# A change to a kernel

A Trainium2 kernel in Tile. Each change is traced through the code before it is run; then its result is given, and at the end why.

## The inputs

From the reference program:

~~~python
D_MODEL = 1024
BATCH = 1
SEQ = 256
DEPTH = 2
DEC_BATCH = 8
DEC_SEQ = 8
PAST_LEN = 2048
PAGE_SIZE = 128
N_META = 16
GLA_HEADS = 4
GLA_DK = D_MODEL // 2 // GLA_HEADS
GLA_DV = D_MODEL // GLA_HEADS
GLA_KEY = GLA_HEADS * GLA_DK
GLA_VAL = GLA_HEADS * GLA_DV
GATE_RANK = 16
GATE_TAU = 16.0
CHUNK = 64
CONV_CH = D_MODEL
CONV_WIDTH = 31
D_FF = 2816
EPS = 1e-6
SPLITS = (GLA_KEY, GLA_KEY, GLA_VAL, GLA_VAL, GATE_RANK, 2 * CONV_CH, D_MODEL, D_MODEL)
D_IN = GLA_KEY * 2 + GLA_VAL * 2 + GATE_RANK + 2 * CONV_CH + 2 * D_MODEL
kernel_name = "gla_conformer_conv_macaron_decode_step"
_first_inputs = setup_inputs
_narrow_inputs = setup_inputs
~~~

The reference program's inputs, by name, type and shape:

~~~text
x_prompt: float32 [1, 256, 1024]
x_sample: float32 [8, 8, 1024]
state_gla: float32 [2, 8, 4, 128, 256]
cache_conv: float32 [2, 8, 30, 1024]
meta_tokens: float32 [16, 1024]
norm_ffn1: float32 [2, 1024]
w_ffn1_gate: float32 [2, 1024, 2816]
w_ffn1_up: float32 [2, 1024, 2816]
w_ffn1_down: float32 [2, 2816, 1024]
norm_mix: float32 [2, 1024]
w_in: float32 [2, 1024, 7184]
w_decay_up: float32 [2, 16, 512]
b_decay: float32 [2, 512]
gla_norm: float32 [2, 1024]
w_dw: float32 [2, 31, 1024]
b_dw: float32 [2, 1024]
conv_norm: float32 [2, 1024]
w_pw: float32 [2, 1024, 1024]
w_out: float32 [2, 1024, 1024]
norm_ffn2: float32 [2, 1024]
w_ffn2_gate: float32 [2, 1024, 2816]
w_ffn2_up: float32 [2, 1024, 2816]
w_ffn2_down: float32 [2, 2816, 1024]
norm_final: float32 [1024]
~~~

## The kernel

This version passes the check below.

~~~python
from contextlib import ExitStack
import numpy as np
import concourse.bass as bass
import concourse.tile as tile
from concourse import mybir
from concourse._compat import with_exitstack
F32 = mybir.dt.float32
F32R = mybir.dt.float32r
U32 = mybir.dt.uint32
AF = mybir.ActivationFunctionType
ALU = mybir.AluOpType
D = 1024
KB = D // 128
DEPTH = 2
META = 16
SEQ = 256
NS = 8
LS = 8
NSAMP = NS * LS
T = SEQ + NSAMP + META
TY = SEQ + NSAMP
TP = 384
PROMPT = META + SEQ
FF = 2816
FB = FF // 128
HEADS = 4
DK = 128
DV = 256
RANK = 16
TAPS = 31
HIST = TAPS - 1
EPS = 1e-6
TAU = 16.0
UP = HIST + PROMPT
US = HIST + LS
UW = UP + NS * US
CHUNK = 128
HALF = CHUNK // 2
NCH = SEQ // CHUNK
O_Q, O_K, O_V, O_G, O_LR = 0, 512, 1024, 2048, 3072
O_A = O_LR + RANK
O_GA = O_A + D
O_MA = O_GA + D
O_MB = O_MA + D
V_F1, V_MIX, V_GLA, V_CN, V_F2, V_BDW = 0, 16, 32, 48, 64, 80
V_FIN = 96
V_DW = 104
NV = V_DW + DEPTH * KB * TAPS
C_ID = 0
C_SEQ = 128
C_PLACE = C_SEQ + NS
TAIL = NSAMP + META
N_CUM = 2 * CHUNK + 2 * TAIL
NC_CONST = C_PLACE + NSAMP
V_WIDTH = (352, 344, 344)
V_OFF = (0, 336, 680)
def weight_plan():
    plan = []
    for l in range(DEPTH):
        plan += [("gu", l, 1, i) for i in range(2 * FB)]
        plan += [("dn", l, 1, i) for i in range(4 * KB)]
        plan += [("glu", l, 0, i) for i in range(6)]
        plan += [("v", l, O_V, i) for i in range(12)]
        plan += [("glu", l, 0, i) for i in range(6, 2 * KB)]
        plan += [("in", l, O_Q, i) for i in range(4)]
        plan += [("in", l, O_K, i) for i in range(4)]
        plan += [("in", l, O_G, i) for i in range(8)]
        plan += [("in", l, O_MA, i) for i in range(8)]
        plan += [("in", l, O_MB, i) for i in range(8)]
        plan += [("pw", l, 0, i) for i in range(8)]
        plan += [("out", l, 0, i) for i in range(8)]
        plan += [("gu", l, 2, i) for i in range(2 * FB)]
        plan += [("dn", l, 2, i) for i in range(4 * KB)]
    return plan
DN_CUT = (0, 6, 11, 17, 22)
def piece_shape(kind, i):
    if kind == "dn":
        return DN_CUT[i % 4 + 1] - DN_CUT[i % 4], 128
    if kind == "v":
        return KB // 4, V_WIDTH[i // 4]
    return KB, 128
class Clocked:
    def __init__(self, eng, add):
        self.eng = eng
        self.add = add
    def __getattr__(self, name):
        fn = getattr(self.eng, name)
        def call(*args, **kw):
            out = kw["out"] if "out" in kw else args[0]
            n = 1
            for x in out.shape[1:]:
                n *= x
            self.add(n * {"reciprocal": 6.25}.get(name, 1.04) + 110.0)
            return fn(*args, **kw)
        return call
@with_exitstack
def trunk_kernel(ctx, tc, wts, x_in, vecs, consts, cumw, masks, wdecay, cache, state,
                 y_out, sp_out, ss_out, u_out):
    nc = tc.nc
    PE, ACT, POOL, SP = nc.tensor, nc.scalar, nc.gpsimd, nc.sync
    clock = {"pe": 0.0, "dve": 0.0}
    def dve_time(t):
        clock["dve"] += t
    DVE = Clocked(nc.vector, dve_time)
    def mm(out, a, b, start, stop, lanes=1):
        n = 1
        for x in b.shape[1:]:
            n *= x
        clock["pe"] += (n / 2.4 + 2.5) * (4 if b.dtype == F32 else 1) / lanes
        PE.matmul(out, a, b, start=start, stop=stop)
    cst = ctx.enter_context(tc.tile_pool(name="cst", bufs=1))
    wpool = ctx.enter_context(tc.tile_pool(name="wts", bufs=2))
    tmp = ctx.enter_context(tc.tile_pool(name="tmp", bufs=2))
    psum = ctx.enter_context(tc.tile_pool(name="psum", bufs=4, space=bass.MemoryType.PSUM))
    h = cst.tile([128, KB, T], F32, name="h")
    xh = cst.tile([128, KB, TP], F32R, name="xh")
    xl = cst.tile([128, KB, TP], F32R, name="xl")
    u = cst.tile([128, KB, UW], F32, name="u")
    vec = cst.tile([128, NV], F32, name="vec")
    con = cst.tile([128, NC_CONST], F32, name="con")
    msk = cst.tile([128, 3 * 128], U32, name="msk")
    ones_d = cst.tile([128, 128], F32, name="ones_d")
    ones_v = cst.tile([128, 128], F32, name="ones_v")
    eps = cst.tile([128, 1], F32, name="eps")
    one = cst.tile([128, 1], F32, name="one")
    scratch = cst.tile([128, 1], F32, name="scratch")
    probs = [cst.tile([128, 3, 128], F32, name=f"probs{i}") for i in range(2)]
    ident = con[:, C_ID:C_ID + 128]
    seqm = con[:, C_SEQ:C_SEQ + NS]
    place = con[:, C_PLACE:C_PLACE + NSAMP]
    def vcol(base, l, b, n=KB):
        return vec[:, base + l * n + b:base + l * n + b + 1]
    def bank(name, tag="mm", bufs=4):
        return psum.tile([128, 512], F32, tag=tag, name=name, bufs=bufs)
    def row(name, bufs=2, dt=F32):
        return tmp.tile([128, T], dt, tag=name, name=name, bufs=bufs)
    def grp(g):
        return slice(g * 128, (g + 1) * 128)
    class Weights:
        RAW = 4
        SPLIT = 5
        LEAD = 3
        def __init__(self):
            self.plan = weight_plan()
            self.raw = {}
            self.hl = {}
            self.loaded = 0
            self.split_to = 0
            self.at = -1
            self.off = [0]
            for kind, _, _, i in self.plan:
                nk, nw = piece_shape(kind, i)
                self.off.append(self.off[-1] + 128 * nk * nw)
        def load(self, upto):
            while self.loaded <= min(upto, len(self.plan) - 1):
                i = self.loaded
                nk, nw = piece_shape(self.plan[i][0], self.plan[i][3])
                t = wpool.tile([128, 1024], F32, tag="raw", name=f"raw{i}", bufs=self.RAW)
                src = wts[self.off[i]:self.off[i + 1]].rearrange("(p c) -> p c", p=128)
                for cs in self.parts(i, nk * nw):
                    SP.dma_start(t[:, cs], src[:, cs])
                self.raw[i] = t
                self.loaded += 1
        def parts(self, i, n):
            return (slice(0, n // 2), slice(n // 2, n)) if i == 0 else (slice(0, n),)
        def split(self, upto):
            while self.split_to <= min(upto, len(self.plan) - 1):
                i = self.split_to
                kind, _, off, piece = self.plan[i]
                nk, nw = piece_shape(kind, piece)
                self.load(i)
                raw = self.raw.pop(i)[:, :nk * nw]
                wh = wpool.tile([128, 1024], F32R, tag="wh", name=f"wh{i}", bufs=self.SPLIT)
                wl = wpool.tile([128, 1024], F32R, tag="wl", name=f"wl{i}", bufs=self.SPLIT)
                late = kind in ("gu", "dn", "out") or (kind == "pw" and piece < 3) or (off == O_MB and piece > 5)
                eng = DVE if late else POOL
                for cs in self.parts(i, nk * nw):
                    ACT.copy(wh[:, cs], raw[:, cs])
                    eng.tensor_tensor(out=wl[:, cs], in0=raw[:, cs], in1=wh[:, cs].bitcast(F32), op=ALU.subtract)
                self.hl[i] = [t[:, :nk * nw].rearrange("p (k c) -> p k c", k=nk) for t in (wh, wl)]
                self.split_to += 1
        def use(self, kind):
            self.at += 1
            i = self.at
            assert self.plan[i][0] == kind, (self.plan[i], kind)
            self.split(i + self.LEAD)
            self.load(self.split_to + self.RAW - 1)
            return self.hl.pop(i)
    W = Weights()
    tasks = []
    filler = [None]
    def fill():
        clock["dve"] = max(clock["dve"], clock["pe"])
        while filler[0] is not None and clock["dve"] < clock["pe"] + 1000.0:
            before = clock["dve"]
            if next(filler[0], 0) == 0:
                filler[0] = None
            if clock["dve"] == before:
                break
    due = []
    now = [0]
    def later(ticks, fn):
        due.append((now[0] + ticks, fn))
    def settle(all_of_it=False):
        for item in sorted(due, key=lambda x: x[0]):
            if all_of_it or item[0] <= now[0]:
                due.remove(item)
                item[1]()
    def tick():
        now[0] += 1
        settle()
        task = tasks.pop(0) if tasks else None
        if task is not None:
            task()
        fill()
    def mm3(out, w, a, k, start, stop, n, wk=None):
        wk = k if wk is None else wk
        wh, wl = w[0][:, wk], w[1][:, wk]
        ah, al = a[0][:, k, 0:n], a[1][:, k, 0:n]
        mm(out[:, 0:n], wh, ah, start, False)
        mm(out[:, 0:n], wh, al, False, False)
        mm(out[:, 0:n], wl, ah, False, stop)
    X = (xh, xl)
    def proj(out, w, a, n=T):
        for k in range(KB):
            mm3(out, w, a, k, k == 0, k == KB - 1, n)
            tick()
    def proj_pair(o0, o1, w0, w1, a, n=T, ready=KB - 1):
        for o, w in ((o0, w0), (o1, w1)):
            for k in range(ready):
                mm3(o, w, a, k, k == 0, False, n)
        for k in range(ready, KB):
            for o, w in ((o0, w0), (o1, w1)):
                mm3(o, w, a, k, False, k == KB - 1, n)
    class Norm:
        def __init__(self):
            self.sum = None
            self.last = None
        def add(self, src, n=T, eng=POOL):
            if self.sum is None:
                self.sum = tmp.tile([128, TP], F32, tag="ssum", name="ssum", bufs=2)
                POOL.memset(self.sum[:, n:TP], 0.0)
                ACT.activation(self.sum[:, 0:n], src, AF.Square)
            else:
                sq = row("sq", bufs=2)
                ACT.activation(sq[:, 0:n], src, AF.Square)
                eng.tensor_tensor(out=self.sum[:, 0:n], in0=self.sum[:, 0:n], in1=sq[:, 0:n], op=ALU.add)
        def rstd(self, ones, n=T):
            return self.inverse(self.mean_sqrt(ones, n), n)
        def add_last(self, src, n=T):
            self.last = row("sq", bufs=2)
            ACT.activation(self.last[:, 0:n], src, AF.Square)
        def mean_sqrt(self, ones, n=T):
            ps = bank("nrm", "aux", 2)
            mm(ps[:, 0:n], ones, self.sum[:, 0:n], True, self.last is None)
            if self.last is not None:
                mm(ps[:, 0:n], ones, self.last[:, 0:n], False, True)
            sd = row("sd", bufs=1)
            ACT.activation(sd[:, 0:n], ps[:, 0:n], AF.Sqrt, bias=eps)
            return sd
        def inverse(self, sd, n=T):
            r = row("rstd", bufs=2)
            DVE.reciprocal(r[:, 0:n], sd[:, 0:n])
            return r
    def emit_x(b, gcol, norm, n=T, add=True):
        src = h[:, b, 0:n]
        ACT.activation(xh[:, b, 0:n], src, AF.Identity, scale=gcol)
        DVE.scalar_tensor_tensor(out=xl[:, b, 0:n], in0=src, scalar=gcol, in1=xh[:, b, 0:n].bitcast(F32),
                                 op0=ALU.mult, op1=ALU.subtract)
        if add:
            norm.add(src, n)
    def ffn(norm, next_block, n=T, ready=KB - 1, aside=None):
        rstd = None
        with tc.tile_pool(name="ffn", bufs=1, reuse_waits="tile") as fp:
            ah = fp.tile([128, FB, T], F32R, name="act_hi")
            al = fp.tile([128, FB, T], F32R, name="act_lo")
            for j in range(FB):
                pg = bank("pg", *(("mm", 4), ("cv", 1))[j % 3 == 2])
                pu = bank("pu", *(("mm", 4), ("cs", 1))[j % 3 == 2])
                w0 = W.use("gu")
                if j == 8 and aside is not None:
                    aside()
                if j == 0:
                    w1 = W.use("gu")
                    proj_pair(pg, pu, w0, w1, X, n, ready)
                    rstd = norm.rstd(ones_d, n)
                else:
                    proj(pg, w0, X, n)
                DVE.tensor_tensor(out=pg[:, 0:n], in0=pg[:, 0:n], in1=rstd[:, 0:n], op=ALU.mult)
                s = row("gate", bufs=2)
                ACT.activation(s[:, 0:n], pg[:, 0:n], AF.Silu)
                if j:
                    w1 = W.use("gu")
                    proj(pu, w1, X, n)
                DVE.tensor_tensor(out=pu[:, 0:n], in0=pu[:, 0:n], in1=rstd[:, 0:n], op=ALU.mult)
                DVE.tensor_tensor(out=pu[:, 0:n], in0=pu[:, 0:n], in1=s[:, 0:n], op=ALU.mult)
                ACT.copy(ah[:, j, 0:n], pu[:, 0:n])
                DVE.tensor_tensor(out=al[:, j, 0:n], in0=pu[:, 0:n], in1=ah[:, j, 0:n].bitcast(F32),
                                  op=ALU.subtract)
            ACT.activation(scratch, eps, AF.Sqrt)
            for m in range(KB):
                pd = bank("pd")
                for q in range(4):
                    w = W.use("dn")
                    for k in range(DN_CUT[q], DN_CUT[q + 1]):
                        mm3(pd, w, (ah, al), k, k == 0, k == FB - 1, n, k - DN_CUT[q])
                DVE.scalar_tensor_tensor(out=h[:, m, 0:n], in0=pd[:, 0:n], scalar=0.5, in1=h[:, m, 0:n],
                                         op0=ALU.mult, op1=ALU.add)
                next_block(m)
    def u_sample(b):
        return u[:, b, UP:UW].rearrange("p (s w) -> p s w", s=NS)
    def mixer(l, norm, next_block):
        last = l == DEPTH - 1
        n = TY if last else T
        skip = META if last else 0
        clock["pe"] = clock["dve"] = 0.0
        mx, gl, kx = ExitStack(), ExitStack(), ExitStack()
        mp = mx.enter_context(tc.tile_pool(name="mix", bufs=1, reuse_waits="tile"))
        gp = gl.enter_context(tc.tile_pool(name="gla", bufs=1, reuse_waits="tile"))
        kp = kx.enter_context(tc.tile_pool(name="key", bufs=1, reuse_waits="tile"))
        lah = mp.tile([128, 3, 512], F32R, tag="wg", name="lah")
        lal = mp.tile([128, 3, 512], F32R, tag="sb", name="lal")
        qt = gp.tile([128, HEADS, T], F32, name="qt")
        kt = gp.tile([128, HEADS, TP], F32, name="kt")
        kuT = gp.tile([128, HEADS, 3, DK], F32, name="kuT")
        v = gp.tile([128, 3, HEADS * DV], F32, name="v")
        qz = gp.tile([128, 2 * (128 + LS)], F32, name="qz")
        kz = gp.tile([128, DK], F32, name="kz")
        POOL.memset(qz, 0.0)
        POOL.memset(kz[0:64], 0.0)
        dec = gp.tile([128, HEADS, 2 * NCH + NS], F32, name="dec")
        rT = gp.tile([128, 3], F32, name="rT")
        alr = kp.tile([128, TP], F32R, name="alr")
        wds = kp.tile([128, 512], F32R, name="wds")
        wdec = kp.tile([128, 512], F32, tag="la", name="wdec", bufs=3)
        wdr = kp.tile([128, 512], F32R, tag="la", name="wdr", bufs=3)
        lr = kp.tile([128, 3, RANK], F32, name="lr")
        la = {}
        cum = kp.tile([128, N_CUM], F32R, name="cum")
        cumr = kp.tile([128, 512], F32, tag="la", name="cumr", bufs=3)
        lrs = kp.tile([128, 3, 128], F32, name="lrs")
        ku = kp.tile([128, HEADS, TP], F32, name="ku")
        ACT.dma_start(wdec, wdecay[l])
        ACT.dma_start(cumr[:, 0:N_CUM], cumw)
        for t in (kt, ku):
            POOL.memset(t[:, :, T:TP], 0.0)
        POOL.memset(lrs, 0.0)
        for c in (RANK, 64 + RANK):
            POOL.memset(lrs[:, :, c:c + 1], 1.0)
        ACT.copy(cum, cumr[:, 0:N_CUM])
        ACT.copy(wds[0:64], wdec[0:64])
        ACT.copy(wdr[64:128], wdec[64:128])
        POOL.tensor_tensor(out=wds[64:128], in0=wdec[64:128], in1=wdr[64:128].bitcast(F32), op=ALU.subtract)
        cnorm = Norm()
        ready = [0]
        def conv_gen():
            for b in range(KB):
                while b >= ready[0]:
                    yield 1
                acc = bank("acc", "cv", 1)
                acs = bank("acs", "cs", 1)
                us = u_sample(b)
                accs = acs[:, 0:NSAMP].rearrange("p (s w) -> p s w", s=NS)
                for i in range(TAPS):
                    wcol = vec[:, V_DW + (l * KB + b) * TAPS + i:V_DW + (l * KB + b) * TAPS + i + 1]
                    for o, src in ((acc[:, skip:PROMPT], u[:, b, skip + i:PROMPT + i]), (accs, us[:, :, i:i + LS])):
                        if i == 0:
                            DVE.tensor_scalar(out=o, in0=src, scalar1=wcol, scalar2=vcol(V_BDW, l, b),
                                              op0=ALU.mult, op1=ALU.add)
                        else:
                            DVE.scalar_tensor_tensor(out=o, in0=src, scalar=wcol, in1=o, op0=ALU.mult, op1=ALU.add)
                    if i == TAPS - 1:
                        ACT.copy(u[:, b, 0:SEQ], acc[:, META:PROMPT])
                        ACT.copy(u[:, b, SEQ:TY], acs[:, 0:NSAMP])
                        if not last:
                            ACT.copy(u[:, b, TY:T], acc[:, 0:META])
                        cnorm.add(u[:, b, 0:n], n)
                    yield 1
        conv = conv_gen()
        def decay_lr():
            for c in (0, 64):
                ACT.copy(lrs[:, :, c:c + RANK].bitcast(F32R), lr)
            POOL.tensor_tensor(out=lrs[:, :, 32:32 + RANK], in0=lr, in1=lrs[:, :, 0:RANK], op=ALU.subtract)
        def decay_alr():
            pt = bank("plr", "aux", 2)
            for g in range(3):
                PE.transpose(pt[:, grp(g)], lrs[:, g], ident)
                clock["pe"] += 108.0
            ACT.copy(alr, pt[:, :TP])
        pz = {}
        def decay_z(g):
            pz[g] = bank("pz", *(("aux", 2) if g < 2 else ("mm", 4)))
            mm(pz[g], alr[:, grp(g)], wds, True, True)
            la[g] = kp.tile([128, 512], F32, tag="la", name="la", bufs=3)
            ACT.activation(la[g], pz[g], AF.Abs)
        def decay_exp():
            for g in range(3):
                ACT.activation(la[g], la[g], AF.Exp, scale=-1.0)
        def decay_ln():
            for g in range(3):
                ACT.activation(la[g], la[g], AF.Ln, bias=one)
        def decay_min(g):
            DVE.scalar_tensor_tensor(out=la[g], in0=pz[g], scalar=0.0, in1=la[g], op0=ALU.min, op1=ALU.subtract)
        def decay_split(g):
            ACT.copy(lah[:, g], la[g])
            POOL.tensor_tensor(out=lal[:, g], in0=la[g], in1=lah[:, g].bitcast(F32), op=ALU.subtract)
        def cumulate(out, hd, g):
            hs = slice(hd * DK, (hd + 1) * DK)
            m = cum[:, 0:2 * CHUNK] if g < NCH else cum[:, 2 * CHUNK:N_CUM]
            mm(out, lah[:, g, hs], m, True, False)
            mm(out, lal[:, g, hs], m, False, True)
        def decay_prompt(hd):
            pb = bank("pb", "aux", 2)
            for g in range(NCH):
                cumulate(pb[:, 2 * g * CHUNK:2 * (g + 1) * CHUNK], hd, g)
            v4 = pb.rearrange("p (g x c) -> p g x c", g=NCH, x=2)
            for dst, x, sign in ((qt, 0, 1.0), (kt, 0, -1.0), (ku, 1, 1.0)):
                ACT.activation(dst[:, hd, 0:SEQ].rearrange("p (g c) -> p g c", g=NCH), v4[:, :, x], AF.Exp,
                               scale=sign / TAU)
            ACT.activation(dec[:, hd, 0:2 * NCH], pb[:, CHUNK - 1::CHUNK], AF.Exp, scale=1.0 / TAU)
        def decay_tail(h0):
            pb = bank("pbt", "aux", 2)
            for e in range(2):
                cumulate(pb[:, 2 * e * TAIL:2 * (e + 1) * TAIL], h0 + e, NCH)
            v4 = pb[:, 0:4 * TAIL].rearrange("p (h x c) -> p h x c", h=2, x=2)
            hh = slice(h0, h0 + 2)
            for dst, x, sign in ((qt, 0, 1.0), (kt, 0, -1.0), (ku, 1, 1.0)):
                ACT.activation(dst[:, hh, SEQ:T], v4[:, :, x], AF.Exp, scale=sign / TAU)
            ACT.activation(dec[:, hh, 2 * NCH:], v4[:, :, 0, LS - 1:NSAMP:LS], AF.Exp, scale=1.0 / TAU)
        def decay_end():
            POOL.memset(ku[:, :, CHUNK - 1:SEQ:CHUNK], 1.0)
        def v_proj(i):
            nw = V_WIDTH[i]
            nv = nw - (RANK if i == 0 else 0)
            pv = [bank("pv", *(("aux", 2) if i == 0 and g < 2 else ("mm", 4))) for g in range(3)]
            def evict(g):
                if i == 0:
                    ACT.activation(lr[:, g], pv[g][:, nv:nw], AF.Identity, scale=rT[:, g:g + 1])
                ACT.activation(v[:, g, V_OFF[i]:V_OFF[i] + nv], pv[g][:, :nv], AF.Identity, scale=rT[:, g:g + 1])
            for c in range(4):
                wh, wl = W.use("v")
                for g in range(3):
                    for k in range(2):
                        kk = 2 * c + k
                        mm(pv[g][:, :nw], xh[:, kk, grp(g)], wh[:, k], kk == 0, False)
                        mm(pv[g][:, :nw], xl[:, kk, grp(g)], wh[:, k], False, False)
                        mm(pv[g][:, :nw], xh[:, kk, grp(g)], wl[:, k], False, kk == KB - 1)
                        tick()
                    if c == 3:
                        evict(g)
        shared = {}
        def glu_block(j):
            pa, pg = bank("pa"), bank("pga")
            w0 = W.use("glu")
            if j == 0:
                w1 = W.use("glu")
                proj_pair(pg, pa, w0, w1, X)
                shared["rstd"] = norm.rstd(ones_d)
                pt = bank("rT", "aux", 2)
                for g in range(3):
                    mm(pt[:, g:g + 1], norm.sum[:, grp(g)], ones_d[:, 0:1], True, True)
                sT = tmp.tile([128, 3], F32, tag="sT", name="sT", bufs=1)
                ACT.activation(sT, pt[:, 0:3], AF.Sqrt, bias=eps)
                DVE.reciprocal(rT, sT)
            else:
                proj(pg, w0, X)
            DVE.tensor_tensor(out=pg[:, :T], in0=pg[:, :T], in1=shared["rstd"], op=ALU.mult)
            s = row("gate", bufs=2)
            ACT.activation(s, pg[:, :T], AF.Sigmoid)
            if j:
                w1 = W.use("glu")
                proj(pa, w1, X)
            DVE.tensor_tensor(out=pa[:, :T], in0=pa[:, :T], in1=shared["rstd"], op=ALU.mult)
            DVE.tensor_tensor(out=u[:, j, HIST:HIST + META], in0=pa[:, TY:T], in1=s[:, TY:T], op=ALU.mult)
            DVE.tensor_tensor(out=u[:, j, HIST + META:UP], in0=pa[:, :SEQ], in1=s[:, :SEQ], op=ALU.mult)
            DVE.tensor_tensor(
                out=u_sample(j)[:, :, HIST:US],
                in0=pa[:, SEQ:TY].rearrange("p (s w) -> p s w", s=NS),
                in1=s[:, SEQ:TY].rearrange("p (s w) -> p s w", s=NS), op=ALU.mult)
            SP.dma_start(u_out[l, j], u[:, j])
            ready[0] = j + 1
            if j == 0:
                filler[0] = conv
        for j in range(3):
            glu_block(j)
        rstd = shared["rstd"]
        v_proj(0)
        at = {0: decay_lr, 20: decay_alr, 50: decay_exp, 54: decay_ln, 118: decay_end}
        for g in range(3):
            at.update({44 + g: lambda g=g: decay_z(g), 63 + 2 * g: lambda g=g: decay_min(g),
                       66 + 4 * g: lambda g=g: decay_split(g)})
        for hd in range(HEADS):
            at[82 + 5 * hd] = lambda hd=hd: decay_prompt(hd)
        at.update({103: lambda: decay_tail(0), 109: lambda: decay_tail(2)})
        tasks.extend([at.get(k) for k in range(119)])
        v_proj(1)
        v_proj(2)
        for j in range(3, KB):
            glu_block(j)
        assert not tasks
        for hd in range(HEADS):
            pq = bank("pq")
            proj(pq, W.use("in"), X, n)
            DVE.scalar_tensor_tensor(out=pq[:, 0:n], in0=pq[:, 0:n], scalar=DK ** -0.5, in1=rstd[:, 0:n],
                                     op0=ALU.mult, op1=ALU.mult)
            DVE.tensor_tensor(out=qt[:, hd, 0:n], in0=pq[:, 0:n], in1=qt[:, hd, 0:n], op=ALU.mult)
        def transposes(hd):
            pt = bank("ptr", "aux", 2)
            for g in range(3):
                PE.transpose(pt[:, grp(g)], ku[:, hd, grp(g)], ident)
                clock["pe"] += 108.0
            ACT.copy(kuT[:, hd], pt[:, :384].rearrange("p (g d) -> p g d", g=3))
            if hd == 0:
                ACT.copy(kz[64:128], pt[64:128, grp(2)])
        for hd in range(HEADS):
            pk = bank("pk")
            proj(pk, W.use("in"), X)
            DVE.tensor_tensor(out=pk[:, :T], in0=pk[:, :T], in1=rstd, op=ALU.mult)
            DVE.tensor_tensor(out=kt[:, hd, :T], in0=pk[:, :T], in1=kt[:, hd, :T], op=ALU.mult)
            DVE.tensor_tensor(out=ku[:, hd, :T], in0=pk[:, :T], in1=ku[:, hd, :T], op=ALU.mult)
            tasks.extend([None] * (7 if hd else 17) + [lambda hd=hd: transposes(hd)])
        def gate_block(b, fn, dst):
            pg = bank("pgate")
            proj(pg, W.use("in"), X, n)
            DVE.tensor_tensor(out=pg[:, 0:n], in0=pg[:, 0:n], in1=rstd[:, 0:n], op=ALU.mult)
            if dst is not None:
                ACT.activation(dst[:, b, 0:n], pg[:, 0:n], fn)
            else:
                s = row("gate", bufs=2)
                ACT.activation(s[:, 0:n], pg[:, 0:n], fn)
                POOL.tensor_tensor(out=wg[:, b, 0:n], in0=wg[:, b, 0:n], in1=s[:, 0:n], op=ALU.mult)
        wg = mp.tile([128, KB, T], F32, tag="wg", name="wg")
        sb = mp.tile([128, KB, T], F32, tag="sb", name="sb")
        gate_block(0, AF.Silu, wg)
        gate_block(1, AF.Silu, wg)
        gate_block(2, AF.Silu, wg)
        while tasks:
            tick()
        kx.close()
        hp = gl.enter_context(tc.tile_pool(name="heads", bufs=1, reuse_waits="tile"))
        s0 = {}
        def load_s0(i):
            if i < 2 * HEADS:
                t = hp.tile([128, NS // 2, DV], F32, tag="s0", name="s0", bufs=3)
                SP.dma_start(t, state[l, i // 2, i % 2])
                s0[i] = t
        for i in range(3):
            load_s0(i)
        def meta_keys(hd, eng=POOL):
            eng.tensor_copy(out=kz[64:128], in_=kuT[64:128, hd, 2])
        def scores(hd, st):
            ps = bank("sc")
            for g in range(3):
                e = min((g + 1) * 128, n)
                mm(ps[:, g * 128:e], kt[:, hd, grp(g)], qt[:, hd, g * 128:e], True, True)
            DVE.copy_predicated(probs[hd % 2].rearrange("p g c -> p (g c)")[:, :n], msk[:, :n], ps[:, :n])
        def prompt_state(hd, st, part):
            vs = slice(hd * DV, (hd + 1) * DV)
            pu = bank("upd", "aux", 2)
            if part == 0:
                sp = st["sp"] = hp.tile([128, 3, DV], F32, tag="sp", name="sp", bufs=1)
                mm(pu[:, 0:DV], kz, v[:, 2, vs], True, True)
                ACT.activation(sp[:, 0], pu[:, 0:DV], AF.Identity, scale=dec[:, hd, 1:2])
                return
            sp = st["sp"]
            for g in range(NCH):
                mm(pu[:, g * DV:(g + 1) * DV], kuT[:, hd, g], v[:, g, vs], True, True)
            for g in range(NCH):
                if g:
                    ACT.activation(sp[:, 2 * g], sp[:, 1], AF.Identity, scale=dec[:, hd, 2 * g + 1:2 * g + 2])
                DVE.scalar_tensor_tensor(out=sp[:, 1], in0=sp[:, 2 * g], scalar=dec[:, hd, 2 * g:2 * g + 1],
                                         in1=pu[:, g * DV:(g + 1) * DV], op0=ALU.mult, op1=ALU.add)
            SP.dma_start(sp_out[l, hd], sp[:, 1])
        def prompt_out(hd, st, vb):
            sp = st["sp"]
            pr = probs[hd % 2]
            o = st["o", vb] = bank("o")
            vs = slice(hd * DV + vb * 128, hd * DV + (vb + 1) * 128)
            ss = slice(vb * 128, (vb + 1) * 128)
            for g in range(NCH):
                mm(o[:, grp(g)], v[:, g, vs], pr[:, g], True, False)
                mm(o[:, grp(g)], sp[:, 2 * g, ss], qt[:, hd, grp(g)], False, True)
            mm(o[:, SEQ:n], v[:, 2, vs], pr[:, 2, 0:n - SEQ], True, False)
        def mask_ku(hd, st):
            km = st["km"] = hp.tile([64, NS, DK], F32, tag="km", name="km", bufs=1)
            src = kuT[0:64, hd, 2]
            POOL.tensor_tensor(out=km, in0=src.unsqueeze(1).to_broadcast([64, NS, DK]),
                               in1=seqm[0:64].unsqueeze(2).to_broadcast([64, NS, DK]), op=ALU.mult)
        def spread_q(hd):
            q5 = qz.rearrange("p (e x) -> p e x", e=2)[:, :, 0:128].rearrange("p e (j c) -> p e j c", c=32)
            POOL.tensor_copy(out=q5[:, :, :, 0:LS],
                             in_=qt[:, hd, SEQ:TY].rearrange("p (e j t) -> p e j t", e=2, t=LS))
        def sample_out(hd, st):
            po = bank("pso", "aux", 2)
            for e in range(2):
                for j in range(NS // 2):
                    c = 128 * e + 32 * j
                    mm(po[32 * j:32 * j + 32, 0:DV], qz[:, c:c + 32], s0[2 * hd + j // 2][:, 2 * (j % 2) + e],
                       e == 0, e == 1, 4)
            os = st["os"] = hp.tile([128, DV], F32, tag="os", name="os", bufs=1)
            ACT.copy(os, po[:, 0:DV])
        def sample_place(hd, st):
            for vb in range(2):
                mm(st["o", vb][:, SEQ:TY], st["os"][:, vb * 128:(vb + 1) * 128], place, False, True)
        def sample_state(hd, st, p):
            km = st["km"]
            pus = [bank("upds", "aux", 2) for _ in range(2)]
            for jj in range(2):
                for e in range(2):
                    r = slice(32 * e, 32 * e + 32)
                    mm(pus[e][:, jj * DV:(jj + 1) * DV], km[r, 4 * e + 2 * p + jj], v[r, 2, hd * DV:(hd + 1) * DV],
                       True, True, 2)
            t = s0.pop(2 * hd + p)
            for jj in range(2):
                for e in range(2):
                    i = 2 * jj + e
                    c = 2 * NCH + 4 * e + 2 * p + jj
                    DVE.scalar_tensor_tensor(out=t[:, i], in0=t[:, i], scalar=dec[:, hd, c:c + 1],
                                             in1=pus[e][:, jj * DV:(jj + 1) * DV], op0=ALU.mult, op1=ALU.add)
            later(4, lambda: SP.dma_start(ss_out[l, hd, p], t))
            later(12, lambda: load_s0(2 * hd + p + 3))
        def head_evict(hd, st):
            ot = st["ot"] = hp.tile([128, 2, T], F32, tag="ot", name="ot", bufs=1)
            st["n"] = Norm()
            for vb in range(2):
                ACT.copy(ot[:, vb, 0:n], st["o", vb][:, 0:n])
                st["n"].add(ot[:, vb, 0:n], n)
        def head_norm_a(hd, st):
            st["sd"] = st["n"].mean_sqrt(ones_v, n)
        def head_norm_b(hd, st):
            r = st["n"].inverse(st["sd"], n)
            ot = st["ot"]
            for vb in range(2):
                b = 2 * hd + vb
                DVE.scalar_tensor_tensor(out=ot[:, vb, 0:n], in0=ot[:, vb, 0:n], scalar=vcol(V_GLA, l, b),
                                         in1=r[:, 0:n], op0=ALU.mult, op1=ALU.mult)
                POOL.tensor_tensor(out=wg[:, b, 0:n], in0=wg[:, b, 0:n], in1=ot[:, vb, 0:n], op=ALU.mult)
        cn = {}
        def conv_norm_a():
            cn["sd"] = cnorm.mean_sqrt(ones_d, n)
        def conv_norm_b():
            cn["r"] = cnorm.inverse(cn["sd"], n)
        def conv_scale(b):
            cb = u[:, b, 0:n]
            DVE.scalar_tensor_tensor(out=cb, in0=cb, scalar=vcol(V_CN, l, b), in1=cn["r"][:, 0:n],
                                     op0=ALU.mult, op1=ALU.mult)
        def conv_act(b):
            ACT.activation(u[:, b:b + KB // 2, 0:n], u[:, b:b + KB // 2, 0:n], AF.Silu)
        def conv_flush():
            while next(conv, 0):
                pass
            filler[0] = None
        def conv_split(b):
            cb = u[:, b, 0:n]
            ACT.copy(cn["ch"][:, b, 0:n], cb)
            DVE.tensor_tensor(out=cn["cl"][:, b, 0:n], in0=cb, in1=cn["ch"][:, b, 0:n].bitcast(F32), op=ALU.subtract)
        hs = [{} for _ in range(HEADS)]
        def head_start(hd):
            st = hs[hd]
            return {0: lambda: (scores(hd, st), spread_q(hd), mask_ku(hd, st)), 1: lambda: prompt_state(hd, st, 0),
                    2: lambda: prompt_state(hd, st, 1)}
        def head_tasks(hd):
            st = hs[hd]
            at = {
                0: lambda: prompt_out(hd, st, 0),
                3: lambda: prompt_out(hd, st, 1),
                5: lambda: sample_out(hd, st),
                9: lambda: sample_state(hd, st, 0),
                12: lambda: (sample_place(hd, st), head_evict(hd, st)),
                15: lambda: sample_state(hd, st, 1),
            }
            if hd + 1 < HEADS:
                at.update({24: lambda: head_norm_a(hd, st), 28: lambda: head_norm_b(hd, st)})
                at[8] = lambda: meta_keys(hd + 1)
                at.update({21 + k: f for k, f in head_start(hd + 1).items()})
            else:
                at.update({7: conv_flush, 13: conv_norm_a, 17: conv_norm_b, 18: lambda: head_norm_a(hd, st),
                           27: lambda: head_norm_b(hd, st), 28: lambda: conv_act(0), 30: lambda: conv_act(KB // 2)})
                for b, k in enumerate((19, 20, 21, 22, 23, 24, 25, 26)):
                    at[k] = lambda b=b: conv_scale(b)
            return [at.get(k) for k in range(29 if hd + 1 < HEADS else 31)]
        at = head_start(0)
        tasks.extend([at.get(k) for k in range(9)])
        for hd in range(HEADS):
            tasks.extend(head_tasks(hd))
        for b in range(3, KB):
            gate_block(b, AF.Silu, wg)
        for b in range(KB):
            gate_block(b, AF.Sigmoid, None)
        for b in range(KB):
            if b == 3:
                while tasks:
                    tick()
                settle(True)
                gl.close()
                lp = mx.enter_context(tc.tile_pool(name="late", bufs=1, reuse_waits="tile"))
                cn["ch"] = lp.tile([128, KB, T], F32R, name="ch")
                cn["cl"] = lp.tile([128, KB, T], F32R, name="cl")
                mh = lp.tile([128, KB, T], F32R, name="mh")
                ml = lp.tile([128, KB, T], F32R, name="ml")
                for c in range(KB):
                    tasks.extend([None, None, lambda c=c: conv_split(c)])
            gate_block(b, AF.Sigmoid, sb)
        while tasks:
            tick()
        C = (cn["ch"], cn["cl"])
        def merge(b, pp):
            DVE.tensor_tensor(out=pp[:, 0:n], in0=pp[:, 0:n], in1=sb[:, b, 0:n], op=ALU.mult)
            DVE.tensor_tensor(out=pp[:, 0:n], in0=pp[:, 0:n], in1=wg[:, b, 0:n], op=ALU.add)
            ACT.copy(mh[:, b, 0:n], pp[:, 0:n])
            DVE.tensor_tensor(out=ml[:, b, 0:n], in0=pp[:, 0:n], in1=mh[:, b, 0:n].bitcast(F32),
                              op=ALU.subtract)
        p0, p1 = bank("pw"), bank("pw")
        w0, w1 = W.use("pw"), W.use("pw")
        proj_pair(p0, p1, w0, w1, C, n)
        merge(0, p0)
        merge(1, p1)
        for b in range(2, KB):
            pp = bank("pw")
            proj(pp, W.use("pw"), C, n)
            merge(b, pp)
        def residual(b, po):
            DVE.tensor_tensor(out=h[:, b, 0:n], in0=po[:, 0:n], in1=h[:, b, 0:n], op=ALU.add)
            next_block(b)
        M = (mh, ml)
        p0, p1 = bank("po"), bank("po")
        w0, w1 = W.use("out"), W.use("out")
        proj_pair(p0, p1, w0, w1, M, n)
        residual(0, p0)
        residual(1, p1)
        for b in range(2, KB):
            po = bank("po")
            proj(po, W.use("out"), M, n)
            residual(b, po)
        mx.close()
    with tc.manual_schedule():
        SP.dma_start(vec[:, :V_DW], vecs[:, :V_DW])
        SP.dma_start(h[:, 0:2], x_in[:, 0:2])
        W.load(1)
        SP.dma_start(h[:, 2:5], x_in[:, 2:5])
        SP.dma_start(h[:, 5:KB], x_in[:, 5:KB])
        W.load(W.RAW - 1)
        DVE.memset(eps, EPS)
        DVE.memset(ones_d, 1.0 / D)
        DVE.memset(ones_v, 1.0 / DV)
        ACT.activation(scratch, eps, AF.Square)
        DVE.memset(one, 1.0)
        for p in probs:
            DVE.memset(p, 0.0)
        def block_to(base, l, n=T):
            nm = Norm()
            return nm, (lambda b: emit_x(b, vcol(base, l, b), nm, n))
        def side_loads(l):
            ACT.dma_start(u, cache[l])
            if l == 0:
                SP.dma_start(con, consts)
                SP.dma_start(msk, masks)
                SP.dma_start(vec[:, V_DW:], vecs[:, V_DW:])
                zero = tmp.tile([128, KB], F32, tag="zero", name="zero", bufs=1)
                DVE.memset(zero, 0.0)
                for t in (xh, xl):
                    ACT.copy(t[:, :, T:TP], zero.unsqueeze(2).to_broadcast([128, KB, TP - T]))
        norm = Norm()
        for b in range(KB):
            emit_x(b, vcol(V_F1, 0, b), norm, add=False)
            if b == 1:
                W.split(1)
        W.split(2)
        for b in range(KB):
            norm.add(h[:, b], eng=DVE)
        for l in range(DEPTH):
            n = TY if l == DEPTH - 1 else T
            nxt, to = block_to(V_MIX, l)
            ffn(norm, to, ready=KB - 1 if l else 2, aside=lambda: side_loads(l))
            norm = nxt
            nxt, to = block_to(V_F2, l, n)
            mixer(l, norm, to)
            norm = nxt
            if l + 1 < DEPTH:
                nxt, to = block_to(V_F1, l + 1)
            else:
                nxt = Norm()
                to = lambda b, nm=nxt: (nm.add if b < KB - 1 else nm.add_last)(h[:, b, 0:TY], TY)
            ffn(norm, to, n)
            norm = nxt
        r = norm.rstd(ones_d, TY)
        for b in range(KB):
            DVE.scalar_tensor_tensor(out=h[:, b, 0:TY], in0=h[:, b, 0:TY], scalar=vec[:, V_FIN + b:V_FIN + b + 1],
                                     in1=r[:, 0:TY], op0=ALU.mult, op1=ALU.mult)
            SP.dma_start(y_out[:, b], h[:, b, 0:TY])
def kernel(**inputs):
    import concourse.bacc as bacc
    from concourse.bass_utils import run_bass_kernel_spmd
    a = {k: np.asarray(v) for k, v in inputs.items()}
    f32 = np.float32
    def blocks(w):
        k, n = w.shape
        return w.reshape(k // 128, 128, n).transpose(1, 0, 2)
    win = [blocks(a["w_in"][l]) for l in range(DEPTH)]
    sq = {("pw", l): blocks(a["w_pw"][l]) for l in range(DEPTH)}
    sq.update({("out", l): blocks(a["w_out"][l]) for l in range(DEPTH)})
    ffw = {(l, f, x): blocks(a[f"w_ffn{f}_{x}"][l])
           for l in range(DEPTH) for f in (1, 2) for x in ("gate", "up", "down")}
    flat = []
    for kind, l, off, i in weight_plan():
        nk, nw = piece_shape(kind, i)
        if kind == "gu":
            src = ffw[l, off, ("gate", "up")[i % 2]][:, :, i // 2 * 128:(i // 2 + 1) * 128]
        elif kind == "dn":
            m, c = divmod(i, 4)
            src = ffw[l, off, "down"][:, DN_CUT[c]:DN_CUT[c + 1], m * 128:(m + 1) * 128]
        elif kind == "glu":
            o = (O_GA, O_A)[i % 2] + i // 2 * 128
            src = win[l][:, :, o:o + 128]
        elif kind == "v":
            m, c = divmod(i, 4)
            ks = slice(c * nk, (c + 1) * nk)
            src = win[l][:, ks, off + V_OFF[m]:off + (V_OFF + (HEADS * DV,))[m + 1]]
            if m == 0:
                src = np.concatenate([src, win[l][:, ks, O_LR:O_LR + RANK]], axis=2)
        elif kind == "in":
            src = win[l][:, :, off + i * nw:off + (i + 1) * nw]
        else:
            src = sq[kind, l][:, :, i * nw:(i + 1) * nw]
        assert src.shape == (128, nk, nw)
        flat.append(src.reshape(-1))
    wts = np.concatenate(flat)
    tok = np.concatenate([a["x_prompt"][0], a["x_sample"].reshape(NSAMP, D), a["meta_tokens"]], axis=0)
    x_in = np.ascontiguousarray(tok.T.reshape(KB, 128, T).transpose(1, 0, 2))
    def cols(v):
        return v.reshape(-1, 128).T
    vecs = np.empty((128, NV), f32)
    for base, name in ((V_F1, "norm_ffn1"), (V_MIX, "norm_mix"), (V_GLA, "gla_norm"), (V_CN, "conv_norm"),
                       (V_F2, "norm_ffn2"), (V_BDW, "b_dw")):
        vecs[:, base:base + 16] = cols(a[name])
    vecs[:, V_FIN:V_FIN + 8] = cols(a["norm_final"])
    vecs[:, V_DW:] = a["w_dw"].reshape(DEPTH, TAPS, KB, 128).transpose(3, 0, 2, 1).reshape(128, -1)
    consts = np.zeros((128, NC_CONST), f32)
    consts[:, C_ID:C_ID + 128] = np.eye(128, dtype=f32)
    pos = np.arange(CHUNK)
    src_pos, dst_pos = pos[:, None], pos[None, :]
    cumw = np.zeros((128, N_CUM), f32)
    cumw[:, 0:CHUNK] = (np.where((src_pos >= HALF) & (src_pos <= dst_pos), 1, 0)
                        - np.where((src_pos < HALF) & (src_pos > dst_pos), 1, 0))
    cumw[:, CHUNK:2 * CHUNK] = src_pos > dst_pos
    cumw[:, 2 * CHUNK - 1] = pos < HALF
    for lo, c in [(i * LS, LS) for i in range(NS)] + [(NSAMP, META)]:
        r = slice(lo, lo + c)
        cumw[r, 2 * CHUNK + lo:2 * CHUNK + lo + c] = src_pos[:c] <= dst_pos[:, :c]
        cumw[r, 2 * CHUNK + TAIL + lo:2 * CHUNK + TAIL + lo + c] = src_pos[:c] > dst_pos[:, :c]
    for s in range(NS):
        consts[s * LS:(s + 1) * LS, C_SEQ + s] = 1
        e, j = divmod(s, NS // 2)
        for t in range(LS):
            consts[32 * j + LS * e + t, C_PLACE + s * LS + t] = 1
    tri = np.triu(np.ones((CHUNK, CHUNK), np.uint32))
    masks = np.zeros((128, 3, 128), np.uint32)
    for g in range(NCH):
        masks[:, g] = tri
    masks[64:64 + META, 2, 64:64 + META] = tri[:META, :META]
    for s in range(NS):
        r = slice(s * LS, (s + 1) * LS)
        masks[r, 2, r] = tri[:LS, :LS]
    wdec = np.zeros((DEPTH, 128, HEADS * DK), f32)
    for c in (0, 32, 64):
        wdec[:, c:c + RANK] = a["w_decay_up"]
    for c in (0, 64):
        wdec[:, c + RANK] = a["b_decay"]
    cache = np.zeros((DEPTH, 128, KB, UW), f32)
    cc = a["cache_conv"].reshape(DEPTH, NS, HIST, KB, 128).transpose(0, 4, 3, 1, 2)
    cache[:, :, :, UP:].reshape(DEPTH, 128, KB, NS, US)[...] = 0
    cview = cache[:, :, :, UP:].reshape(DEPTH, 128, KB, NS, US).copy()
    cview[..., :HIST] = cc
    cache[:, :, :, UP:] = cview.reshape(DEPTH, 128, KB, NS * US)
    state = np.ascontiguousarray(
        a["state_gla"].reshape(DEPTH, 2, 2, 2, HEADS, DK, DV).transpose(0, 4, 2, 5, 3, 1, 6)
        .reshape(DEPTH, HEADS, 2, DK, NS // 2, DV))
    feeds = {
        "wts": wts, "x_in": x_in, "vecs": vecs,
        "consts": consts, "cumw": cumw, "masks": masks.reshape(128, 384), "wdecay": wdec, "cache": cache, "state": state,
    }
    outs = {
        "y": (128, KB, TY), "sp": (DEPTH, HEADS, DK, DV),
        "ss": (DEPTH, HEADS, 2, DK, NS // 2, DV), "u": (DEPTH, KB, 128, UW),
    }
    nc = bacc.Bacc("TRN2", target_bir_lowering=False, num_devices=1)
    args = [nc.dram_tensor(f"in_{k}", v.shape, mybir.dt.from_np(v.dtype), kind="ExternalInput").ap()
            for k, v in feeds.items()]
    args += [nc.dram_tensor(f"out_{k}", s, F32, kind="ExternalOutput").ap() for k, s in outs.items()]
    with tile.TileContext(nc) as tc:
        trunk_kernel(tc, *args)
    res = run_bass_kernel_spmd(nc, [{f"in_{k}": v for k, v in feeds.items()}], core_ids=[0]).results[0]
    y = np.asarray(res["out_y"]).transpose(2, 1, 0).reshape(TY, D)
    ub = np.asarray(res["out_u"])
    up = ub[:, :, :, UP - HIST:UP].transpose(0, 3, 1, 2).reshape(DEPTH, 1, HIST, D)
    us = ub[:, :, :, UP:].reshape(DEPTH, KB, 128, NS, US)[..., US - HIST:]
    us = us.transpose(0, 3, 4, 1, 2).reshape(DEPTH, NS, HIST, D)
    sp = np.asarray(res["out_sp"]).reshape(DEPTH, 1, HEADS, DK, DV)
    ss = np.asarray(res["out_ss"]).reshape(DEPTH, HEADS, 2, DK, 2, 2, DV).transpose(0, 5, 2, 4, 1, 3, 6)
    ss = ss.reshape(DEPTH, NS, HEADS, DK, DV)
    c = np.ascontiguousarray
    return (c(y[:SEQ].reshape(1, SEQ, D)), c(y[SEQ:].reshape(NS, LS, D)), c(sp), c(up), c(ss), c(us))
~~~

## The check

Each version is built for the chip and then run in the instruction-level simulator with its race detector on. The run must end, and the outputs must be finite and agree with the reference within bounds. A version can fail by a data race, a semaphore race, a deadlock, NaN or inf, wrong values, a read of memory that it has not written, or a refusal by the build. The simulator fills memory that was never written with NaN and refuses most reads of bytes that still belong to an earlier tile. Tile gives a tile its slot at its first write; tiles of one tag take their slots in the order in which the code first writes them, while other ready work may be reordered; a deadlock over slots is found when the kernel is built. The race detector takes semaphore waits and drains, with what follows from them, as order. Queue order serves between TensorE's matmuls and transposes, except in the row-tile case below; on another engine it does not order a compute instruction's write after an earlier compute instruction's read, whatever the distance. It also counts as data races, when nothing orders them, two engines on one PSUM bank and 32-partition quadrant, reads included; two matmuls from different row tiles of one tiling mode into one bank and quadrant; and two Pool instructions in which different Q7 cores both read or both write the same 16 partitions, the cores being counted from each operand's start partition. A wait on an engine's compute instruction covers its earlier compute instructions. Most reads of SBUF or PSUM bytes last written under another tensor's name are refused, padding included.

## Change 1, to the kernel above

~~~diff
--- before.py
+++ after.py
@@ -674,11 +674,11 @@
                 at[8] = lambda: meta_keys(hd + 1)
                 at.update({21 + k: f for k, f in head_start(hd + 1).items()})
             else:
-                at.update({7: conv_flush, 13: conv_norm_a, 17: conv_norm_b, 18: lambda: head_norm_a(hd, st),
-                           27: lambda: head_norm_b(hd, st), 28: lambda: conv_act(0), 30: lambda: conv_act(KB // 2)})
-                for b, k in enumerate((19, 20, 21, 22, 23, 24, 25, 26)):
-                    at[k] = lambda b=b: conv_scale(b)
-            return [at.get(k) for k in range(29 if hd + 1 < HEADS else 31)]
+                at.update({17: conv_flush, 21: conv_norm_a, 25: conv_norm_b, 34: lambda: head_norm_a(hd, st),
+                           37: lambda: head_norm_b(hd, st), 35: lambda: conv_act(0), 36: lambda: conv_act(KB // 2)})
+                for b in range(KB):
+                    at[26 + b] = lambda b=b: conv_scale(b)
+            return [at.get(k) for k in range(29 if hd + 1 < HEADS else 38)]
         at = head_start(0)
         tasks.extend([at.get(k) for k in range(9)])
         for hd in range(HEADS):
@@ -688,7 +688,7 @@
         for b in range(KB):
             gate_block(b, AF.Sigmoid, None)
         for b in range(KB):
-            if b == 3:
+            if b == 4:
                 while tasks:
                     tick()
                 settle(True)
~~~

### Trace

1. Hunks, in order.
 - Hunk 1 moves the last head's tasks: `conv_flush` 7→17, `conv_norm_a` 13→21, `conv_norm_b` 17→25, `conv_scale(b)` 19..26→26..33, `head_norm_a` 18→34, `head_norm_b` 27→37, `conv_act` 28/30→35/36. The list grows from 31 to 38. Touched: tags `ssum`, `sq`, `sd`, `rstd`, `ot`, PSUM tags `aux`, `cv`, `cs`, and buffers `u` and `wg`.
 - Hunk 2 moves the drain, `gl.close()` and the opening of pool `late` from b == 3 to b == 4.

2. Dictionary keys. The base keys of head 3 are 0, 3, 5, 9, 12, 15; the new ones are 17, 21, 25, 26..33, 34, 35, 36, 37. None repeats, so nothing is overwritten. `range(38)` reaches 37, so `head_norm_b` is not cut off. `lambda b=b` binds each block by value.

3. Tick budget. Tasks: 9 + 3·29 + 38 = 134. Each `proj` ticks 8 times. `gate_block` 3..7 gives 40, the eight MA blocks 64, MB blocks 0..3 give 32, in all 136. The first task runs on tick 1 and the last on tick 134, inside MB block 3. `while tasks: tick()` then finds an empty list, `settle(True)` flushes the delayed DMAs, and only then does `gl.close()` run. Could a head task touch `ot`, `os` or `km` after the close? No: all 134 run before it.

4. After the close, 24 entries are queued for `conv_split` (8 × 3). MB blocks 4..7 give 32 ticks, and the following `while tasks` would take any left over. `proj_pair(p0, p1, w0, w1, C, n)` therefore comes after all eight splits. The `late` pool has the same four tiles and still opens after `gl` closes, so no space is added. MB block 3 writes only `sb[:, 3]`, which lives in `mp`.

5. Tag `sd`, one slot. Head 2's `head_norm_b`, its task 28, reads the last earlier `sd`. Then 21 writes, 25 reads, 34 writes, 37 reads. Does a second `sd` get its first write while the first still has a reader to come? No; the pairs are disjoint.

6. Tag `rstd`, two slots. `shared["rstd"]` holds one through MB block 7. `cn["r"]` takes the other at 25 and its last reader is `conv_scale(7)` at 33. Head 3's `r` needs a slot at 37. If 37 had stood before 33, DVE would wait on its own later instruction; with 33 < 37 the slot is free in queue order. Head 2's `r` ended at its task 28.

7. Tag `ssum`, two slots. `cnorm.sum` stays live from the first finished conv block to 21. Head 3's sum is first written at 12 by `POOL.memset(self.sum[:, n:TP], 0.0)` and `ACT.activation`; head 2's sum was last read at its task 24. That makes two live tiles. Head 3's lives on to 34. The next new one is in `emit_x` from `residual`, after all tasks. Two slots suffice.

8. Tag `sq`: in the mixer each tile is written by ACT and read at once by POOL in `add`, so conv blocks finishing between 7 and 17 hold no slot across tasks. POOL operands there start at partition 0 over 128 partitions, so core k stays on its own 16 partitions, as the Trainium skill's GPSIMD page describes.

9. Late conv. Does a longer-running generator meet another user of `cv` or `cs`? Those tags are otherwise used only in `ffn`, which starts after `mixer` returns. Until 17 `fill()` keeps calling `next(filler[0], 0)`; `conv_flush` then exhausts the generator, or gets 0 at once if it is already done. `conv_norm_a` at 21 thus sees all eight `cnorm.add` calls, and the sum is complete in both layers.

10. Values of `u`. `conv_scale(0..7)` at 26..33 needs `cn["r"]`, set at 25. `conv_act(0)` at 35 covers blocks 0..3, and `conv_act(4)` at 36 covers 4..7; both follow every scale and precede every split. Each block is scaled once and activated once.

11. `aux` banks. After `sample_state(hd, st, 1)` at 15, with two banks read by DVE at once, come `nrm` at 21 (read by the ACT square root in the same task) and `nrm` at 34. Each bank's readers are issued before the next tile needs its slot. The row-tiled matmuls of 15 put each of the two row tiles in its own bank (`pus[e]`), and those reads separate them from `nrm`.

12. `wg[:, 6]` and `wg[:, 7]` are multiplied by `ot` at 37, on tick 134. Their Silu writes came by tick 40 and their sigmoid factors by 104; multiplication commutes, and `merge` reads later. `ot` has one slot and no later claimant.

13. Weighing. No slot is requested before its holder's last reader, no value is read early, and the weight order in `W.use` is unchanged. The riskiest access is head 3's `rstd` at 37, closed by `at[26 + b]` ending at 33. The forecast is a pass.

Verdict before the run: it passes the check (chance of passing: 95 in 100).

### Result

The version passed the check. It also gave the right result on a Trainium2 chip.

## Why change 1 passed

A near version deadlocked:

~~~text
DeadlockException: Deadlock detected!
Tile sd_5298 (needed by I-5299, InstActivation from kernel.py::259) is waiting for a slot of tag 'sd' (without tag= or offset=, a tile's tag is its name) of pool 'tmp' (bufs=1); all of that tag's slots are held by sd_5285.
Tile raw137_5310 (needed by I-5311, InstDMACopy from kernel.py::161) is waiting for a slot of tag 'raw' of pool 'wts' (bufs=4); all of that tag's slots are held by raw133_5035, raw134_5118, raw135_5186, raw136_5259.
If the tiles on a line above must be live at the same time, raise bufs= for their tag or give some of them another tag.
  line 897, in kernel: with tile.TileContext(nc) as tc:
~~~

From that version to this one (the hunks that bear on the fault; 5 others are left out):

~~~diff
--- before.py
+++ after.py
@@ -682,8 +675,8 @@
                 at.update({21 + k: f for k, f in head_start(hd + 1).items()})
             else:
-                at.update({17: conv_flush, 19: lambda: head_norm_a(hd, st), 22: conv_norm_a, 26: conv_norm_b,
-                           35: lambda: head_norm_b(hd, st), 36: lambda: conv_act(0), 37: lambda: conv_act(KB // 2)})
+                at.update({17: conv_flush, 21: conv_norm_a, 25: conv_norm_b, 34: lambda: head_norm_a(hd, st),
+                           37: lambda: head_norm_b(hd, st), 35: lambda: conv_act(0), 36: lambda: conv_act(KB // 2)})
                 for b in range(KB):
-                    at[27 + b] = lambda b=b: conv_scale(b)
+                    at[26 + b] = lambda b=b: conv_scale(b)
             return [at.get(k) for k in range(29 if hd + 1 < HEADS else 38)]
         at = head_start(0)
~~~

The easiest place to break is tag `sd`, which has one slot: `sd = row("sd", bufs=1)`. Among the head tasks, each `sd` is written by a task that calls `mean_sqrt` and read by a later task that calls `inverse`. So the task numbers of the last head must keep the pairs apart.

Here they do: `21: conv_norm_a`, `25: conv_norm_b`, then `34: lambda: head_norm_a(hd, st)` and `37: lambda: head_norm_b(hd, st)`. Head 2's pair ended at its task 28.

The near version had `19: lambda: head_norm_a(hd, st), 22: conv_norm_a, 26: conv_norm_b` and `35: lambda: head_norm_b(hd, st)`. There `conv_norm_a` asks for the slot at 22 while the head's `sd` is held until 35. `conv_scale`, the reads of `sd` at 26 and 35 and later work stand behind the blocked write in the code.

The message fits: `sd_5298` waits and "all of that tag's slots are held by sd_5285". That these are the convolution's and the head's tiles is likely, since the message names only ids. The `raw137_5310` line is likely a follow-on, with ACT stuck before its weight copies.

The rule, from the message and the code: in a hand-ordered schedule, a one-slot tile must have its last reader issued before the tag's next first write if that reader would otherwise wait behind the blocked write.

The trace in hindsight. Step 5 decided it: `sd` is written at 21, read at 25, written at 34 and read at 37. The near version nests these pairs and deadlocks there. Step 13 names `rstd` at 37 as riskiest, with 33 before it. That ordering holds too, but the near run tests `sd`, not `rstd`.

Recounted: 9 + 87 + 38 = 134 tasks against 40 + 64 + 32 = 136 ticks, and 24 split entries against 32 ticks. The pass settles the doubts about the `gl` close, the `aux` banks and the later `conv_flush`, and the chip run gave the right result.

To carry over. When tasks that write and read a one-slot tile are renumbered in a hand-ordered schedule, list every write and last read of that tag in task order, and check that no second write falls between a write and its last read.
